# A change to a kernel

A Trainium2 kernel in raw Bass. Each change is traced through the code before it is run; then its result is given, and at the end why.

## The inputs

From the reference program:

~~~python
D_MODEL = 1024
BATCH = 1
SEQ = 256
DEPTH = 1
GRID_W = 64
MEM_LEN = 256
HG_HEADS = 8
HG_DIM = 128
HG_WIDTH = HG_HEADS * HG_DIM
HG_CHUNK = 64
NA_HEADS = 8
NA_DIM = 64
NA_WIDTH = NA_HEADS * NA_DIM
NA_KH = 8
NA_KW = 16
CA_HEADS = 4
CA_DIM = 128
CA_WIDTH = CA_HEADS * CA_DIM
N_BRANCH = 3
D_FF = 2816
CONV_W = 3
EPS = 1e-6
F_FLOOR = 1e-12
MASK_NEG = -1e30
IN_SIZES = (HG_WIDTH,) * 5 + (NA_WIDTH,) * 3 + (CA_WIDTH,) + (D_MODEL,) * N_BRANCH
IN_COLS = sum(IN_SIZES)
DEPTH_2 = 2
N_MIXERS = 2
N_RWKV_LAYERS = (DEPTH_2 + 1) // 2
N_GMLP_LAYERS = DEPTH_2 // 2
N_MEM = 256
RWKV_HEAD = 64
RWKV_HEADS = D_MODEL // RWKV_HEAD
LORA_DECAY = 64
LORA_AAA = 64
LORA_GATE = 160
GN_EPS = 64e-5
GMLP_CHUNK = 128
GMLP_WIDTH = 2 * D_MODEL
GMLP_GROUP_DIM = 128
GMLP_GROUPS = GMLP_WIDTH // GMLP_GROUP_DIM
XATTN_HEADS = 4
XATTN_HEAD_DIM = D_MODEL // XATTN_HEADS
RMS_EPS = 1e-6
_drawn_inputs = setup_inputs
def setup_inputs(seed=0):
    out = dict(first_inputs(seed))
    for name, value in second_inputs(seed + 1).items():
        if name != "x":
            out[name + "_2"] = value
    return out
def setup_inputs(seed=0):
    import zlib
    import numpy as np
    out = dict(_drawn_inputs(seed))
    spreads = {}
    factors = {'norm_mix': 3.487,
     'hg_gnorm': 4.847,
     'na_rpb': 3.557,
     'mem_norm': 8.0,
     'conv_b': 5.129,
     'mem_norm_2': 6.436,
     'xattn_norm_2': 8.0,
     'rwkv_w1_2': 4.467,
     'rwkv_w2_2': 4.595,
     'rwkv_k_k_2': 3.447,
     'rwkv_ln_b_2': 8.0,
     'gmlp_v_norm_2': 6.969,
     'ffn2_norm_2': 3.661,
     'gmlp_b_s_2': 2.883}
    for name, (base, spread) in spreads.items():
        noise = np.random.default_rng([zlib.crc32(name.encode()), seed]).standard_normal(out[name].shape)
        drawn = base * np.exp(spread * noise) if base else spread * noise
        out[name] = __import__('jax').numpy.asarray(drawn.astype(out[name].dtype))
    for name, factor in factors.items():
        out[name] = (out[name] * factor).astype(out[name].dtype)
    return out
~~~

## The kernel

This version passes the check below. Parts that the changes do not touch are left out, as marked.

~~~python
from contextlib import ExitStack
import numpy as np
import concourse.bass as bass
from concourse import mybir
F32 = mybir.dt.float32
F32R = mybir.dt.float32r
I32 = mybir.dt.int32
ALU = mybir.AluOpType
ACT = mybir.ActivationFunctionType
AX = mybir.AxisListType.X
P = 128
D = 1024
# ... lines 13 to 15 left out
FF = 2816
FIT = FF // 256
# ... lines 18 to 32 left out
BANKS = 4
# ... lines 34 to 88 left out
consts_in ones_in params_in first_in x_in mem_in mem_rest mem_root mem2_in bias_in bias_rest rows_in out_done piece_done high_done low_done op_high op_low u_evac
# ... lines 90 to 97 left out
rw_std rw_out fin_gain fin_log fin_inv fin_log2 fin_logs fin_std gm_vnorm gm_vstd gm_vout0 gm_vout1 gm_mask gm_mix gm_mixed gm_root gm_up
# ... lines 99 to 126 left out
def build(nc, a):
    ctx = ExitStack()
    with ctx:
        def sb(name, shape):
            return ctx.enter_context(nc.sbuf_tensor(name, shape, F32))
        t = Bag()
        def both(name, pages=1):
# ... lines 134 to 148 left out
        t.wl = [ctx.enter_context(nc.sbuf_tensor(f"wl{i}", [P, 1024], F32R)) for i in range(PIECE_SLOTS)]
        t.pages, t.page_r = both("pages", N_PAGES)
        t.page = [t.pages[:, i * FP:(i + 1) * FP] for i in range(N_PAGES)]
        t.const = sb("const", [P, N_CONST])
        t.param = sb("param", [P, N_PARAM + 2 * KT])
        t.rstd = sb("rstd", [P, T])
        t.stat = sb("stat", [P, 48])
        t.lb = sb("lb", [P, 48])
        t.pc = sb("pc", [P, KT * NCH])
        t.centre = sb("centre", [P, P])
        t.zrow = ctx.enter_context(nc.sbuf_tensor("zrow", [P, P], mybir.dt.bfloat16))
        t.ps = ctx.enter_context(nc.psum_tensor("ps", [P, 8, 512], F32))
        s = {n: ctx.enter_context(nc.semaphore(n)) for n in SEM_NAMES}
        s["raw_in"] = [ctx.enter_context(nc.semaphore(f"raw_in{i}")) for i in range(RAW_SLOTS)]
        block = ctx.enter_context(nc.Block())
        @block.sync
        def _(sp):
            load_program(sp, a, t, s)
        @block.tensor
        def _(pe):
            tensor_program(pe, t, s)
        @block.scalar
        def _(act):
            scalar_program(act, a, t, s)
        @block.vector
        def _(dve):
            vector_program(dve, t, s)
        @block.gpsimd
        def _(pool):
            pool_program(pool, t, s)
def cst(t, name, rows=P):
    return t.const[0:rows, CCOL[name]:CCOL[name] + 128]
def folded(t, name):
    return t.const[:, CCOL[name]:CCOL[name] + CH]
def par(t, name, i=0, n=1):
    c = PCOL[name] + i
    return t.param[:, c:c + n]
def tiles(ap, n=KT):
    return ap.rearrange("p (n t) -> p n t", n=n)
def load_program(sp, a, t, s):
    def load(n, slot, first=False):
        if not first:
            sp.wait_ge(s["low_done"], n * 2 - 2)
        src = a.stream[n] if isinstance(n, int) else a.stream[bass.ds(n, 1)].rearrange("a p n -> p (a n)")
        sp.dma_start(t.raw[slot][:], src).then_inc(s["raw_in"][slot], 16)
    half = FP // 2
    sp.dma_start(t.page[0][:, 0:half], a.mem_t[:, 0:half]).then_inc(s["mem_in"], 16)
    sp.dma_start(t.param[:, 0:N_PARAM], a.params).then_inc(s["params_in"], 16)
    sp.dma_start(t.raw[0][:, 0:half], a.stream[0][:, 0:half]).then_inc(s["first_in"], 16)
    sp.dma_start(t.page[0][:, half:FP], a.mem_t[:, half:FP]).then_inc(s["mem_rest"], 16)
    sp.dma_start(t.raw[0][:, half:FP], a.stream[0][:, half:FP]).then_inc(s["raw_in"][0], 16)
    sp.dma_start(t.const[:, 0:P], a.consts[:, 0:P]).then_inc(s["ones_in"], 16)
    load(1, 1, first=True)
    sp.dma_start(t.x[:], a.x_t).then_inc(s["x_in"], 16)
    sp.dma_start(t.const[:, P:N_CONST], a.consts[:, P:N_CONST]).then_inc(s["consts_in"], 16)
    def bias(n):
        row, h = n // NA_H, n % NA_H
        part = slice(NA_COLS * (1 - row % 2), NA_COLS * (2 - row % 2))
        dst = t.page[14 + row // 2][part, :].rearrange("p (h r c) -> p h r c", h=NA_H, r=4)
        sp.dma_start(dst[:, h], a.bias_window(h, row)).then_inc(s["bias_rest" if row // 2 else "bias_in"], 16)
    windows = T // NA_COLS * NA_H
    for k in range(windows // 2):
        load(RAW_SLOTS + k, k % RAW_SLOTS)
        for n in range(4 * (k - 4), min(4 * (k - 3), windows)) if k >= 4 else ():
            bias(n)
    rounds = N_BLK // RAW_SLOTS
    with sp.Fori(1 + windows // 2 // RAW_SLOTS, rounds) as i:
        for k in range(RAW_SLOTS):
            load(i * RAW_SLOTS + k, k)
    for n in range(rounds * RAW_SLOTS, N_BLK):
        load(n, n % RAW_SLOTS)
    for q in range(4):
        c = slice(q * 512, (q + 1) * 512)
        sp.wait_ge(s["norm_out"], KT * (len(PLAIN) - 1) + 2 * q + 2)
        sp.dma_start(a.out[:, c], t.h[:, c]).then_inc(s["out_done"], 16)
def tensor_program(pe, t, s):
    ps = t.ps
    def split_mm(out, w, act, start, stop, weights_move=False):
        for q, (x, y) in enumerate(((0, 0), (0, 1), (1, 0))):
# ... lines 228 to 233 stand in the diff
        return t.wh[i], t.wl[i]
    def bank_free(n):
        if not isinstance(n, int) or n >= BANKS:
            pe.wait_ge(s["u_evac"], n - (BANKS - 1))
    def up_piece(n, bank, b, hf, act, name=None, at_=None):
        if hf == 0:
            bank_free(n)
        w = piece(b, hf) if at_ is None else piece(*at_)
        for kk in range(4):
            k = 4 * hf + kk
            operand_part(name, k)
            for j in range(2):
                cols = slice(kk * 256 + j * P, kk * 256 + (j + 1) * P)
                mm = split_mm(ps[:, bank, j * T:(j + 1) * T], [x[:, cols] for x in w],
                              [x[:, k * T:(k + 1) * T] for x in act],
                              start=hf == 0 and j == 0 and kk == 0, stop=k == KT - 1)
        mm.then_inc(s["piece_done"], 1)
    def token_piece(n, bank, b, hf, act, name=None):
        if hf == 0:
            bank_free(n)
        w = piece(b, hf)
        for kk in range(4):
            k = 4 * hf + kk
            operand_part(name, k)
            for tb in range(TB):
                mm = split_mm(ps[:, bank, tb * 256:(tb + 1) * 256], [x[:, kk * 256:(kk + 1) * 256] for x in w],
                              [x[:, k * T + tb * P:k * T + (tb + 1) * P] for x in act],
                              start=hf == 0 and tb == 0 and kk == 0, stop=k == KT - 1, weights_move=True)
        mm.then_inc(s["piece_done"], 1)
    def up_block(n, bank, b, act, name=None, between=lambda: None):
        for hf in range(2):
            if hf:
                between()
            up_piece(n, bank, b, hf, act, name)
    def wide_block(n, bank, b, name=None, between=lambda: None):
        bank_free(n + 1)
        for hf in range(2):
            if hf:
                between()
            wh, wl = piece(b, hf)
            for run in ((0, 1), (2, 3)) if name and hf else (range(4),):
                for part in range(2):
                    for kk in run:
                        k = 4 * hf + kk
                        if part == 0:
                            operand_part(name, k)
                        for j in range(2):
                            cols = slice(kk * 256 + j * P, kk * 256 + (j + 1) * P)
                            if part == 0:
                                mm = pe.matmul(ps[:, bank + j, :], wh[:, cols], t.norm_r[:, 2 * k * T:2 * (k + 1) * T],
                                               start=k == 0, stop=False, skip_group_check=True)
                            else:
                                mm = pe.matmul(ps[:, bank + j, T:2 * T], wl[:, cols], t.sq_r[:, k * T:(k + 1) * T],
                                               start=False, stop=k == KT - 1, skip_group_check=True)
            mm.then_inc(s["piece_done"], 1)
    def token_block(n, bank, b, act, name=None):
        for hf in range(2):
            token_piece(n, bank, b, hf, act, name)
    def half_project(seg, act, first, count=2):
        for n in range(first, first + count):
            bank_free(SEG[seg] + n)
            w = piece(BLK[seg] + n // 2, n % 2)
            for j in range(2):
                for k in range(4):
                    mm = split_mm(ps[:, (SEG[seg] + n) % BANKS, j * T:(j + 1) * T],
                                  [x[:, k * 256 + j * P:k * 256 + (j + 1) * P] for x in w],
                                  [x[:, k * T:(k + 1) * T] for x in act], start=j == 0 and k == 0, stop=k == 3)
            mm.then_inc(s["piece_done"], 1)
    def project(seg, act, first=0, n=4, groups=1, token=False, name=None):
        n0, b0 = SEG[seg] + first, BLK[seg] + first
        body = token_block if token else up_block
        if groups > 1:
            with pe.Fori(0, groups) as i:
                for k in range(n):
                    body(i * n + (n0 + k), (n0 + k) % BANKS, At(i * n + (b0 + k), b0 + k), act)
            return
        for k in range(n):
            body(n0 + k, (n0 + k) % BANKS, b0 + k, act, None if k else name)
    def operand_part(name, k):
        if name and k % 2 == 0:
            pe.wait_ge(s["op_low"], 4 * OPERAND[name] + (k // 2 + 1))
    def operand(name):
        pe.wait_ge(s["op_low"], 4 * (OPERAND[name] + 1))
    def norm_sum(name):
        parts, bank = norm_partial(t, name), 6 if name == "mem2" else 4
        pe.wait_ge(s["norm_part"], 2 * NORM[name] + 2)
        pe.matmul(ps[:, bank, 0:T], cst(t, "ones"), parts[:, 0:T], start=True, stop=True).then_inc(s["norm_sum"], 1)
    def first_norm_sum(name):
        pe.wait_ge(s["fin_gain"], 3)
        pe.wait_ge(s["norm_sq"], 2 * NORM[name] + 2)
        for k in range(KT):
            mm = pe.matmul(ps[:, 5, 0:T], t.page[3][:, k * P:(k + 1) * P], t.page[12][:, k * T:(k + 1) * T],
                           start=k == 0, stop=k == KT - 1)
        mm.then_inc(s["fin_gain"], 1)
    norm_parts = (t.sq_r, t.h_r)
    def ffn(f, seg, name):
        n, b = SEG[seg], BLK[seg]
        def down(step, blk, buf):
            pe.wait_ge(s["hidden_ready"], step + (f * FIT + 1))
            hid = hidden_parts(t, buf)
            for k in range(2):
                w = piece(blk, k)
                for j in range(KT):
                    mm = split_mm(ps[:, 4 + j // 2, (j % 2) * T:(j % 2 + 1) * T], [x[:, j * P:(j + 1) * P] for x in w],
                                  [x[:, k * T:(k + 1) * T] for x in hid], start=False, stop=False)
                mm.then_inc(s["piece_done"], 1)
        def sums():
            norm_sum(name)
        up_block(n, n % BANKS, b, norm_parts, name)
        up_block(n + 1, (n + 1) % BANKS, b + 1, norm_parts, between=sums)
        pe.wait_ge(s["norm_var"], NORM[name] + 1)
        pe.wait_ge(s["zero_row"], 1)
        for bank in range(4, 8):
            pe.matmul(ps[:, bank, 0:1], t.zrow[:, :], t.zrow[:, 0:1], start=True, stop=True,
                      skip_group_check=True)
        trips = (FIT - 1) // 2
        with pe.Fori(0, trips - 1) as i:
            for k in range(2):
                r = b + 2 + 3 * k
                for j in range(2):
                    m = n + 2 + 2 * k + j
                    up_block(i * 4 + m, m % BANKS, At(i * 6 + (r + j), r + j), norm_parts)
                down(i * 2 + k, At(i * 6 + (r + 2), r + 2), k)
        r = b + 2 + 6 * (trips - 1)
        for j in range(4):
            m = n + 2 + j + 4 * (trips - 1)
            up_block(m, m % BANKS, r + j, norm_parts)
# ... lines 361 to 366 stand in the diff
            for k in range(2):
                mm = split_mm(ps[:, 4 + j // 2, (j % 2) * T:(j % 2 + 1) * T], [x[:, j * P:(j + 1) * P] for x in parts[k]],
                              [x[:, k * T:(k + 1) * T] for x in hid], start=False, stop=False)
            if j % 2:
                mm.then_inc(s["acc_done"], 1)
        pe.wait_ge(s["acc_done"], 4 * (f + 1))
        pe.sem_inc(s["piece_done"], 2)
    def swiglu(f, seg, name):
        n, b = SEG[seg], BLK[seg]
        def sums():
            if f == 1:
                norm_sum("mem2")
            norm_sum(name)
            if f == 1:
                first_norm_sum(name)
        for st in range(FIT):
            wide_block(n + 4 * st, n % BANKS, b + 2 * st, None if st else name)
            wide_block(n + 4 * st + 2, (n + 2) % BANKS, b + 2 * st + 1, between=(lambda: None) if st else sums)
        def down_part(w, entries):
            for low_part in range(2):
                for e in entries:
                    jj, k = divmod(e, HT)
                    for j in range(2):
                        cols, bank = slice(e % 4 * 256 + j * P, e % 4 * 256 + (j + 1) * P), down_bank(jj) + j
                        hid = hidden_tile(t, f, k)
                        if low_part:
                            mm = pe.matmul(ps[:, bank, T:2 * T], w[1][:, cols], hid[:, 0:T], start=False,
                                           stop=k == HT - 1, skip_group_check=True)
                        else:
                            mm = pe.matmul(ps[:, bank, :], w[0][:, cols], hid, start=k == 0, stop=False,
                                           skip_group_check=True)
            return mm
        pe.wait_ge(s["norm_var"], NORM[name] + 1)
        for p in range(HT):
            w = piece(b + 2 * FIT + p // 2, p % 2)
            if p == 0:
                pe.wait_ge(s["hidden_ready"], f * FIT + FIT - 2)
            if p == 4:
                pe.wait_ge(s["hidden_ready"], (f + 1) * FIT)
            quarter = 4 * p // HT
            if 4 * p % HT == 0 and quarter >= 2:
                pe.wait_ge(s["x_up"], 4 * f + quarter - 1)
            cut = (4 * p + 3) // HT * HT
            if 4 * p < cut:
                down_part(w, range(4 * p, cut))
                if cut // HT >= 2:
                    pe.wait_ge(s["x_up"], 4 * f + cut // HT - 1)
                mm = down_part(w, range(cut, 4 * p + 4))
            else:
                mm = down_part(w, range(4 * p, 4 * p + 4))
            mm.then_inc(s["piece_done"], 1)
    def attention(head, between, ahead):
        def scores(heads):
            made = [(g, head(g)) for g in heads]
            for g, a in made:
                if a.ready:
                    pe.wait_ge(s["u_evac"], a.ready)
            if heads[0] >= 2:
                pe.wait_ge(s["att_exp"], heads[-1] - 1)
            for qb in range(TB):
                for g, a in made:
                    mm = pe.matmul(ps[:, 4 + g % 2, qb * 256:(qb + 1) * 256], a.q[:, qb * P:(qb + 1) * P], a.k,
                                   start=True, stop=True)
            mm.then_inc(s["att_scores"], len(heads))
        def turn(g):
            pe.wait_ge(s["att_prob"], g + 1)
            if g >= 1:
                pe.wait_ge(s["att_turned_sb"], g)
            for qb in range(TB):
                for mb in range(TB):
                    mm = pe.transpose(ps[:, 6, mb * 256 + qb * P:mb * 256 + (qb + 1) * P],
                                      att_buf(t, g)[:, qb * 256 + mb * P:qb * 256 + (mb + 1) * P], cst(t, "ident"))
            mm.then_inc(s["att_turned"], 1)
        def mix(heads):
            made = [(g, head(g)) for g in heads]
            for g, a in made:
                if a.mix_ready:
                    pe.wait_ge(s["u_evac"], a.mix_ready)
            pe.wait_ge(s["att_turned_sb"], heads[-1] + 1)
            if heads[0] >= 1:
                pe.wait_ge(s["att_low"], heads[0])
            for mb in range(TB):
                for g, a in made:
                    mm = pe.matmul(ps[a.rows, 7, 0:T], a.v(mb), att_turned(t, g)[:, mb * T:(mb + 1) * T],
                                   start=mb == 0, stop=mb == TB - 1, skip_group_check=True)
# ... lines 452 to 494 left out
    for b in range(TB):
        pe.matmul(ps[:, 5, b:b + 1], norm_partial(t, "mem")[:, b * P:(b + 1) * P], cst(t, "ones")[:, 0:1],
                  start=b == 0, stop=True, skip_group_check=True)
# ... lines 498 to 505 left out
    project("w_in", norm_parts, n=16, name="mix0")
    def value_blocks(first_scores):
        project("w_in", norm_parts, first=16, n=1, token=True)
        first_scores()
        project("w_in", norm_parts, first=17, n=1, token=True)
    def projection_piece(k):
        at_ = WOVEN + k // 2
        n = SEG["w_in"] + at_
        (token_piece if 20 <= at_ < 24 else up_piece)(n, n % BANKS, BLK["w_in"] + at_, k % 2, norm_parts)
    attention(branch_head, projection_piece, value_blocks)
    def branch_project(m):
        half_project("na_o", (t.work_r[:, 0:half], t.work_r[:, half:FP]), 2 * m)
    def scores_free(i):
        if i < 4:
            if i == 3:
                pe.wait_ge(s["att_low"], NA_H + CA_H)
            return
        last = i - 4 if i < 16 else 2 * i - 19
        if last < 4:
            pe.wait_ge(s["hg_taken"], last + 1)
        else:
            pe.wait_ge(s["hg_kept"], last - 3)
    def step_scores(i):
        level, hh = HG_STEPS[i]
        keys, queries = hg_buf(t, i)
        if level == "same":
            pe.wait_ge(s["hg_ksum"], 1)
            pe.wait_ge(s["u_evac"], SEG["w_in"] + 12)
            keys, queries = (t.page[n][:, hh * 1024:(hh + 1) * 1024] for n in (2, 0))
        else:
            pe.wait_ge(s["hg_gh"], i - 1)
        scores_free(i)
        for j in range(8):
            at_ = j // 2 * T + j % 2 * P
            if level == 128:
                other = j // 2 * T + (1 - j % 2) * P
                mm = pe.matmul(ps[:, hg_bank(i) + j // 4, (j % 4) * P:(j % 4 + 1) * P], keys[:, at_:at_ + P],
                               queries[:, other:other + P], start=True, stop=True)
                continue
            for par in range(2):
                k_, q_ = at_ + par * CH, at_ + (1 - par if level == CH else par) * CH
                mm = pe.matmul(ps[par * CH:(par + 1) * CH, hg_bank(i), j * CH:(j + 1) * CH], keys[:, k_:k_ + CH],
                               queries[:, q_:q_ + CH], start=True, stop=True)
        mm.then_inc(s["hg_sc"], 1)
    for i in range(len(HG_STEPS)):
        at_ = step_block(i)
        if at_ == 40:
            pe.wait_ge(s["att_low"], NA_H + CA_H)
            branch_project(0)
        elif at_:
            project("w_in", norm_parts, first=at_, n=1)
        if i == len(HG_STEPS) - 1:
            branch_project(1)
        step_scores(i)
    pe.wait_ge(s["hg_joined"], 1)
    for h in range(HG_H):
        if h % 4 == 0:
            pe.wait_ge(s["hg_taken"], 5 + h // 4)
        for qb in range(TB):
            for b in range(TB):
                kept = (t.page[14] if b == qb else t.page[12])[:, (h * 2 + b) * P:(h * 2 + b + 1) * P]
                mm = pe.matmul(ps[:, 4 + h // 2, (h % 2) * T + qb * P:(h % 2) * T + (qb + 1) * P],
                               t.page[1][:, b * D + h * HG_D:b * D + (h + 1) * HG_D], kept, start=b == 0, stop=b == 1)
        if h % 2:
            mm.then_inc(s["hg_av"], 1)
    cross = tuple(t.page_r[5][:, c:c + half] for c in (0, half))
    half_project("ca_o", cross, 0, 1)
    for q in range(4):
        pe.wait_ge(s["hg_sq"], q + 1)
        pe.matmul(ps[:, 4 + q, :], cst(t, "ones"), t.page[6][:, q * 512:(q + 1) * 512],
                  start=True, stop=True).then_inc(s["hg_var"], 1)
    half_project("ca_o", cross, 1, 3)
    project("hg_o", (t.page_r[6], t.page_r[13]), name="hg")
    project("w_out", (t.page_r[11], t.page_r[10]), name="merged")
    ffn(0, "ffn0", "ffn0")
    swiglu(1, "ffn1", "ffn1")
    mem2 = (t.page_r[5], t.page_r[6])
    project("mem2_k", mem2, n=1, name="mem2")
    norm_sum("mix1")
    project("mem2_k", mem2, first=1, n=3)
# ... lines 586 to 591 stand in the diff
        w = piece(b, hf)
        for kk in range(4):
            k = 4 * hf + kk
            for bank, name, part in ((4, "rw_w", 0), (5, "rw_a", 0), (6, "rw_g", 1)):
                cols = slice(kk * 256 + part * P, kk * 256 + (part + 1) * P)
                mm = split_mm(ps[:, bank, 0:T], [x[:, cols] for x in w],
                              [x[:, k * T:(k + 1) * T] for x in mix_parts(t, name)], start=k == 0, stop=k == KT - 1)
        mm.then_inc(s["piece_done"], 1)
    w = piece(b + 1, 0)
    for k in range(KT):
        mm = split_mm(ps[:, 7, 0:T], [x[:, k * P:(k + 1) * P] for x in w],
                      [x[:, k * T:(k + 1) * T] for x in mix_parts(t, "rw_g")], start=k == 0, stop=k == KT - 1)
    mm.then_inc(s["piece_done"], 1)
    def read_block(k):
        n, b = SEG["rw_r"] + k, BLK["rw_r"] + 1 + k
        for hf in range(2):
            at_ = (BLK["rw_r"] + hf, 1 - hf) if k == 0 else (b, hf)
            up_piece(n, n % BANKS, b, hf, mix_parts(t, "rw_r"), None if k else "rw_r", at_)
    read_block(0)
    operand("lora")
    w = piece(BLK["rw_r"] + 1, 1)
    for which in range(2):
        for j in range(KT):
            if which and j % 2 == 0:
                pe.wait_ge(s["lora_out"], j // 2 + 1)
            mm = split_mm(ps[:, 4 + j // 2, (j % 2) * T:(j % 2 + 1) * T], [x[:, j * P:(j + 1) * P] for x in w],
                          [x[:, which * T:(which + 1) * T] for x in inner], start=True, stop=True)
            if j % 2:
                mm.then_inc(s["lora_mm"], 1)
    pe.wait_ge(s["lora_mm"], 8)
    pe.sem_inc(s["piece_done"], 1)
    read_block(1)
    for q in range(4):
        pe.wait_ge(s["rw_kk2"], q + 1)
        if q == 0:
            pe.wait_ge(s["lora_out"], 8)
        pe.matmul(ps[:, 4 + q, :], cst(t, "head_ones"), t.page[13][:, q * 512:(q + 1) * 512],
                  start=True, stop=True).then_inc(s["rw_kksum"], 1)
    read_block(2)
    read_block(3)
    w = (*piece(BLK["lora2"], 0), *piece(BLK["lora2"], 1))
    for j in range(KT):
        if j % 2 == 0:
            pe.wait_ge(s["rw_kkfloor"], j // 2 + 1)
        for c in range(2):
            mm = split_mm(ps[:, 4 + j // 2, (j % 2) * T:(j % 2 + 1) * T], [x[:, j * P:(j + 1) * P] for x in w[2 * c:2 * c + 2]],
                          [x[:, (2 + c) * T:(3 + c) * T] for x in inner], start=c == 0, stop=c == 1)
    mm.then_inc(s["piece_done"], 2)
    project("mem2_v", mem2, n=1, token=True)
    for q in range(4):
        if q == 0:
            pe.wait_ge(s["rw_bonus_in"], 1)
            pe.wait_ge(s["lora_out"], 9)
        pe.matmul(ps[:, 4 + q, :], cst(t, "head_ones"), t.work[:, q * 512:(q + 1) * 512],
                  start=True, stop=True).then_inc(s["rw_bonus_sum"], 1)
    project("mem2_v", mem2, first=1, n=2, token=True)
    def turn_tokens(q):
        src = (t.page[4], t.page[11], t.page[9])[q // 4]
        b, c0 = q % 4 // 2, q % 2 * 4
        if q == 0:
            pe.wait_ge(s["rw_dec"], 1)
        if q == 8:
            pe.wait_ge(s["u_evac"], SEG["rw_v"] + 4)
            pe.wait_ge(s["rw_centre"], 1)
        if q < 4:
            pe.wait_ge(s["rw_bonus_sb"], q + 1)
        else:
            pe.wait_ge(s["rw_t_sb"], q - 3)
        for c in range(4):
            made = ps[:, 4 + q % 4, c * P:(c + 1) * P]
            tokens = src[:, (c0 + c) * T + b * P:(c0 + c) * T + (b + 1) * P]
            if q >= 8:
                mm = pe.matmul(made, tokens, t.centre[:], start=True, stop=True)
            else:
                mm = pe.transpose(made, tokens, cst(t, "ident"))
        mm.then_inc(s["rw_t"], 1)
    project("rw_v", mix_parts(t, "rw_v"), n=2, name="rw_v")
    for q in range(8):
        turn_tokens(q)
# ... lines 671 to 686 left out
        bank = 4 * (g % 2) + 2
# ... lines 688 to 698 left out
        bank = 4 * (g % 2)
# ... lines 700 to 714 left out
        bank, level, inv = 4 * (g % 2), rw_level(t, g), rw_inverse(t, g)
# ... lines 716 to 721 left out
        bank, y, inv = 4 * (g % 2) + 2, rw_product(t, g), rw_inverse(t, g)
# ... lines 723 to 734 left out
        bank, y, inv = 4 * (g % 2) + 2, rw_product(t, g), rw_inverse(t, g)
# ... lines 736 to 755 left out
    def next_level(g0, before, lv, second=invert_z):
# ... lines 757 to 784 left out
    def value_part(n_, c, e, start):
        par, b = n_ % 2, n_ // 2
        return pe.matmul(ps[home(c, par), 2 * (c // 4) + e, rhs_at(n_, c)], unit(RW_M(t), c, e, b)[rows[par]],
                         vt[rows[par], token_cols(b, c, e)], start=start, stop=False, skip_group_check=True)
# ... lines 789 to 793 left out
                        for p in range(2):
                            mm = value_part(2 * b + par, 4 * p + 2 * h + (p ^ phase), par ^ turn,
                                            phase == 0 and b == 0 and h == 0)
        return mm
    def key_part(n_, p):
        po, b = rows[n_ % 2], n_ // 2
        for c in stream(p):
            for e in range(2):
                at_ = c % 4 * CH
                pe.matmul(ps[rows[e], 5 + 2 * p, at_:at_ + CH], kt_[po, token_cols(b, c, e)], vt[po, token_cols(b, c, e)],
                          start=at_ == 0, stop=False, skip_group_check=True)
    def stream(p):
        return range(4 * p, 4 * p + 4)
    def state_part(n_, p):
        par, b = n_ % 2, n_ // 2
        pe.wait_ge(s[f"rw_s{p}"], n_)
        for c in stream(p):
            tok = halves(c, b)[par]
            for e in range(2):
                mm = pe.matmul(ps[home(c, par), 2 * p + e, rhs_at(n_, c)], A[rows[e], tok],
                               rw_state(t, n_)[rows[e], c * CH:(c + 1) * CH], start=False, stop=True,
                               skip_group_check=True)
        mm.then_inc(s[f"rw_rhs{p}"], 1)
    def solve(n_, p):
        par, b = n_ % 2, n_ // 2
        pe.wait_ge(s[f"rw_rhs_sb{p}"], n_ + 1)
        for h in range(2):
            for e in range(2):
                for odd in range(2):
                    c = 4 * p + 2 * h + odd
                    at_, out_ = p * 256 + e * P + h * CH, 256 + (2 * e + h) * CH
                    mm = pe.matmul(ps[rows[par], 4 + 2 * p + odd, out_:out_ + CH], rw_turned(t, c, e, b)[home(c, par)],
                                   rw_rhs(t)[home(c, par), at_:at_ + CH], start=not odd or n_ == NCH - 1, stop=True,
                                   skip_group_check=True)
        mm.then_inc(s[f"rw_u{p}"], 1)
    def push(n_, p):
        par, b = n_ % 2, n_ // 2
        pe.wait_ge(s[f"rw_u_sb{p}"], n_ + 1)
        for c in stream(p):
            for e in range(2):
                at_ = c % 4 * CH
                mm = pe.matmul(ps[rows[e], 5 + 2 * p, at_:at_ + CH], bt[rows[par], token_cols(b, c, e)],
                               usb[rows[par], used(b, c, e)], start=False, stop=True, skip_group_check=True)
        mm.then_inc(s[f"rw_ds{p}"], 1)
    begun = set()
    def read(n_, c, e, left, right):
        key = (c // 2, e)
        at_ = c % 2 * T + n_ * CH
        mm = pe.matmul(ps[rows[e], c // 2, at_:at_ + CH], left, right, start=key not in begun, stop=False,
                       skip_group_check=True)
        begun.add(key)
        return mm
    def read_tokens(half_, turn):
        for b in range(TB):
            for source, matrix in ((vt, RW_RK(t)), (usb, RW_RB(t))):
                for c in range(2):
                    for e in range(2):
                        for par in range(2):
                            c_ = 4 * half_ + c + 2 * (par ^ turn)
                            cols = token_cols(b, c_, e) if source is vt else used(b, c_, e)
                            mm = read(2 * b + par, c_, e, source[rows[par], cols], unit(matrix, c_, e, b)[rows[par]])
        return mm
    def read_state(n_):
        for c in range(KT):
            for e in range(2):
                mm = read(n_, c, e, rw_state(t, n_)[rows[e], c * CH:(c + 1) * CH],
                          R[rows[e], halves(c, n_ // 2)[n_ % 2]])
        return mm
    pe.wait_ge(s["rw_masked"], KT // 2)
    pe.wait_ge(s["rw_zt_sb"], inv_at(2, last) + 1)
    value_parts(0).then_inc(s["rw_phase"], 1)
    pe.wait_ge(s["rw_zt_sb"], inv_at(3, last) + 1)
    for p in range(2):
        key_part(0, p)
    pe.wait_ge(s["rw_phase"], 1)
    value_parts(1).then_inc(s["rw_phase"], 1)
    for n_ in range(NCH):
        for p in range(2):
            if n_ > 0:
# ... lines 873 to 883 stand in the diff
    pe.wait_ge(s["rw_masked"], 3 * (KT // 2))
    for p in range(2):
        pe.wait_ge(s[f"rw_u_sb{p}"], NCH)
    pe.wait_ge(s["rw_turn"], 1)
    for half_ in range(2):
        read_tokens(half_, 0).then_inc(s["rw_turn"], 1)
    for half_ in range(2):
        pe.wait_ge(s["rw_turn"], 2 + half_)
        read_tokens(half_, 1).then_inc(s["rw_yt"], 1)
    for q in range(4):
# ... lines 894 to 899 stand in the diff
        def scores(h):
            pe.wait_ge(s["u_evac"], SEG[f"xq{i}"] + h + 1)
            for qb in range(TB):
                for c in range(2):
                    cols = (2 * h + c) * T
                    mm = pe.matmul(ps[:, memory_bank(i, "score", h), qb * 256:(qb + 1) * 256], t.page[0][:, cols + qb * P:cols + (qb + 1) * P],
                                   t.page[14][:, cols:cols + T], start=c == 0, stop=c == 1)
            mm.then_inc(s["att_scores"], 1)
        def turn(h):
            pe.wait_ge(s["att_prob"], g0 + h + 1)
            if h >= 2:
                pe.wait_ge(s["att_turned_sb"], g0 + h - 1)
            for qb in range(TB):
                for mb in range(TB):
                    mm = pe.transpose(ps[:, memory_bank(i, "turned", h), mb * 256 + qb * P:mb * 256 + (qb + 1) * P],
                                      memory_probs(t, h)[:, qb * 256 + mb * P:qb * 256 + (mb + 1) * P], cst(t, "ident"))
            mm.then_inc(s["att_turned"], 1)
        def mix(h):
            pe.wait_ge(s["att_turned_sb"], g0 + h + 1)
            if h >= 2:
                pe.wait_ge(s["att_low"], g0 + h - 1)
            for c in range(2):
                for mb in range(TB):
                    at_ = mb * D + h * XA_D + c * P
                    mm = pe.matmul(ps[:, memory_bank(i, "out", h), c * T:(c + 1) * T], t.page[15][:, at_:at_ + P],
                                   memory_turned(t, h)[:, mb * T:(mb + 1) * T], start=mb == 0, stop=mb == TB - 1)
            mm.then_inc(s["att_out"], 1)
        return scores, turn, mix
    def memory_attention(i, name):
        project(f"xq{i}", norm_parts, n=1, name=name)
        project(f"xq{i}", norm_parts, first=1, n=1)
        norm_sum(name)
        project(f"xq{i}", norm_parts, first=2, n=1)
        scores, turn, mix = memory_heads(i)
        scores(0)
        project(f"xq{i}", norm_parts, first=3, n=1)
        scores(1)
        scores(2)
        turn(0)
        scores(3)
        for h in range(1, XA_H):
            turn(h)
            mix(h - 1)
        mix(XA_H - 1)
        for k in range(4):
            n = SEG[f"xo{i}"] + k
            bank_free(n)
            for hf in range(2):
                w = piece(BLK[f"xo{i}"] + k, hf)
                for kk in range(4):
                    c = 4 * hf + kk
                    if k == 0 and c % 2 == 0:
                        pe.wait_ge(s["att_low"], NA_H + CA_H + XA_H * i + c // 2 + 1)
                    for j in range(2):
                        mm = split_mm(ps[:, n % BANKS, j * T:(j + 1) * T],
                                      [x[:, kk * 256 + j * P:kk * 256 + (j + 1) * P] for x in w],
                                      [t.page_r[q][:, c * T:(c + 1) * T] for q in (2, 1)],
                                      start=c == 0 and j == 0, stop=c == KT - 1)
                mm.then_inc(s["piece_done"], 1)
    memory_attention(0, "x0")
    swiglu(2, "ffn2", "ffn2")
    swiglu(3, "ffn3", "ffn3")
    project("gm_u", norm_parts, n=2, name="mix2")
    pe.wait_ge(s["norm_part"], 2 * NORM["mix2"] + 2)
    for b in range(TB):
        pe.matmul(ps[:, 5, b:b + 1], norm_partial(t, "mix2")[:, b * P:(b + 1) * P], cst(t, "ones")[:, 0:1],
                  start=b == 0, stop=True, skip_group_check=True)
    norm_sum("mix2")
    project("gm_v", norm_parts, groups=2, token=True)
    def mix_quarters(qs):
        for q in qs:
            mix_pair(q)
    def mix_pair(q):
        if q % 2 == 0:
            pe.wait_ge(s["gm_vout0"], q // 2 + 1)
            pe.wait_ge(s["gm_vout1"], q // 2 + 1)
        if q >= 4:
            pe.wait_ge(s["gm_mixed"], q - 3)
        for j in range(4):
            g, b = 2 * q + j // 2, j % 2
# ... lines 980 to 1017 left out
def ends(st):
    return isinstance(st, int) and st == FIT - 1
def last_down(f):
    return BLK[f"ffn{f}"] + 3 * FIT - 1
# ... lines 1022 to 1030 left out
    both = t.page_r[page][:, st % 2 * 4 * T:(st % 2 + 1) * 4 * T].rearrange("p (k a t) -> p k a t", a=2, t=T)
# ... lines 1032 to 1133 left out
def norm_table(t, s):
# ... lines 1135 to 1137 left out
    rows = {
        "mem": (t.page[0], (s["mem_in"], 16, 0), ("mem_norm", 0), t.page[1]),
        "mix0": (x, (s["x_in"], 16, 0), ("norm_mix", 0), low),
        "ffn0": (x, (s["u_evac"], seg["w_out"] + 2, 2), ("norm_ffn", 0), h),
# ... lines 1142 to 1144 left out
        "x0": (x, (s["u_evac"], seg["rw_o"] + 2, 2), ("xattn_norm_2", 0), h),
        "ffn2": (x, (s["u_evac"], seg["xo0"] + 2, 2), ("ffn2_norm_2", 0), h),
        "ffn3": (x, (s["x_up"], 8 + 2, 2), ("ffn1_norm_2", 8), h),
        "mix2": (x, (s["x_up"], 12 + 2, 2), ("mix_norm_2", 8), low),
        "x1": (x, (s["u_evac"], seg["gm_o"] + 2, 2), ("xattn_norm_2", 8), h),
        "ffn4": (x, (s["u_evac"], seg["xo1"] + 2, 2), ("ffn2_norm_2", 8), h),
# ... lines 1151 to 1157 left out
def scalar_program(act, a, t, s):
    ps = t.ps
# ... lines 1160 to 1185 left out
    def norm_squares(name, dst, halves=(0, 1)):
        i = NORM[name]
        src, (sem, first, step), _, _ = norms[name]
# ... lines 1189 to 1226 left out
    def late_quarter(name, q):
        src, (sem, first, step), gain, _ = norms[name]
# ... lines 1229 to 1243 left out
    def take(n, bank, b, dst, func=ACT.Copy):
# ... lines 1245 to 1248 left out
        f(dst, src, func).then_inc(s["u_evac"], 1)
# ... lines 1250 to 1337 left out
    for k in range(2):
# ... lines 1339 to 1342 left out
        act.wait_ge(s["u_evac"], n)
# ... lines 1344 to 1347 left out
        ins.then_inc(s["u_evac"], 1)
    def take_sigmoids(at_):
# ... lines 1350 to 1354 left out
        f(t.page[2 + d][:, c], ps[:, n % BANKS, :], ACT.Sigmoid, scale=-1.0).then_inc(s["u_evac"], 1)
# ... lines 1356 to 1433 left out
    for i in range(len(HG_STEPS)):
# ... lines 1435 to 1442 left out
        if i == len(HG_STEPS) - 2:
            act.wait_ge(s["u_evac"], SEG["w_in"] + 40)
# ... lines 1445 to 1478 left out
    def hidden_high(fi, st, k):
        act.wait_ge(s["hidden_made"], st + (fi * FIT + 1))
        f(hidden_parts(t, k)[0], t.work[:, k * 512:(k + 1) * 512], ACT.Copy).then_inc(s["hidden_high"], 1)
    def ffn(fi, seg, early, late, prev=None, end=lambda *step: None):
        b = BLK[seg]
        trips = (FIT - 1) // 2
# ... lines 1485 to 1529 left out
    def conv_middle(st, tile, k, half):
        act.wait_ge(s["u_evac"], st * 2 + (SEG["ffn0"] + half + 1))
# ... lines 1532 to 1550 left out
    def swiglu(fi, seg, prev=None, first=3, then=None):
# ... lines 1552 to 1556 left out
        def hidden_high(st):
            act.wait_ge(s["hidden_made"], st + (fi * FIT + 1))
            f(hidden_pair(t, fi, st)[0], tiles(t.work[:, st % 2 * 512:(st % 2 + 1) * 512], 2),
              ACT.Copy).then_inc(s["hidden_high"], 1)
        for st in range(FIT):
# ... lines 1562 to 1571 left out
            act.wait_ge(s["gate_scaled"], st + ((fi - 1) * FIT + 1))
# ... lines 1573 to 1576 left out
        d = b + 2 * FIT
        for k in range(FIT - 1):
# ... lines 1579 to 1617 left out
    def take_read(k):
        n = SEG["rw_r"] + k
        act.wait_ge(s["piece_done"], 2 * (BLK["rw_r"] + 1 + k) + (1 if k == 0 else 2))
        f(t.page[7][:, k * 512:(k + 1) * 512], ps[:, n % BANKS, :], ACT.Copy).then_inc(s["u_evac"], 1)
# ... lines 1622 to 1712 left out
    for q in range(4):
# ... lines 1714 to 1717 left out
        f(t.page[2][:, c], t.page[2][:, c], ACT.Exp, scale=-0.5).then_inc(s["rw_std"], 1)
# ... lines 1719 to 1770 left out
    def gate_gelu(k):
        c = slice(k * 512, (k + 1) * 512)
        act.wait_ge(s["u_evac"], (SEG["gm_u"] + k if k < 2 else SEG["gm_w"] + k - 2) + 1)
# ... lines 1774 to 1777 left out
    for k in range(8):
# ... lines 1779 to 1784 left out
        ins.then_inc(s["u_evac"], 1)
        act.wait_ge(s["u_evac"], n + 1)
# ... lines 1787 to 1818 left out
def vector_program(dve, t, s):
    ps = t.ps
# ... lines 1821 to 1867 left out
    def norm_scale(name, rstd=None):
        src, _, gain, dst = norms[name]
# ... lines 1870 to 1881 left out
    def late_quarters(name, quarters):
        src, _, gain, _ = norms[name]
# ... lines 1884 to 1902 left out
    def residual(seg, first=0, n=4, then=None):
        for k in range(first, first + n):
# ... lines 1905 to 1911 left out
            tt(t.x[:, c], ps[:, n_ % BANKS, :], t.x[:, c], ALU.add).then_inc(s["u_evac"], 1)
# ... lines 1913 to 2007 left out
    for k in range(2):
        dve.wait_ge(s["piece_done"], 2 * (BLK["mem_k"] + k) + 2)
        tt(t.page[10][:, k * 512:(k + 1) * 512].rearrange("p (n t) -> p n t", n=2),
           ps[:, (SEG["mem_k"] + k) % BANKS, :].rearrange("p (n t) -> p n t", n=2),
           mem2_rstd(t).unsqueeze(1).broadcast_to([P, 2, T]), ALU.mult).then_inc(s["u_evac"], 1)
# ... lines 2013 to 2019 left out
    def forget(d):
        dve.wait_ge(s["u_evac"], SEG["w_in"] + 4 * (d + 1))
# ... lines 2022 to 2126 left out
    def gated(m):
        seg, gate = (("na_o", 8), ("ca_o", 9))[m // 2]
        dve.wait_ge(s["att_gates"], m // 2 + 1)
        for k in (m % 2 * 2, m % 2 * 2 + 1):
# ... lines 2131 to 2134 left out
            tt(dst[:, c], ps[:, n % BANKS, :], t.page[gate][:, c], ALU.mult).then_inc(s["u_evac"], 1)
            dve.wait_ge(s["u_evac"], n + 1)
# ... lines 2137 to 2186 left out
    for k in range(4):
# ... lines 2188 to 2191 left out
        tt(t.work[:, c], ps[:, n % BANKS, :], t.page[2][:, c], ALU.mult).then_inc(s["u_evac"], 1)
        dve.wait_ge(s["u_evac"], n + 1)
# ... lines 2194 to 2198 left out
    def hidden(fi, st, k, make, between=lambda: None):
# ... lines 2200 to 2204 left out
        dve.wait_ge(s["hidden_high"], st + (fi * FIT + 1))
# ... lines 2206 to 2221 left out
    def ffn(fi, seg, early, step, links, prev=None, end=lambda st, k: None):
        trips = (FIT - 1) // 2
# ... lines 2224 to 2270 left out
    def conv_scale(st, k, half):
        dve.wait_ge(s["piece_done"], 2 * BLK["ffn0"] + 2 + 2 * half if isinstance(st, int) and st == 0
                    else st * 6 + (2 * BLK["ffn0"] + 2 * half - 2 * ends(st)))
        scaled(t.page[13][:, k * 1024 + half * 512:k * 1024 + (half + 1) * 512],
               ps[:, (SEG["ffn0"] + 2 * k + half) % BANKS, :].rearrange("p (n t) -> p n t", n=2),
               2).then_inc(s["u_evac"], 1)
# ... lines 2277 to 2298 left out
    def swiglu(fi, seg, prev=None, then=None, after=lambda q: None):
        n0, b = SEG[seg], BLK[seg]
        late_norm(seg, prev)
        def whole(out, bank, done):
# ... lines 2303 to 2305 left out
            dve.sem_inc(s["u_evac"], 2)
        for st in range(FIT):
            k, done = st % 2, 2 * ((fi - 1) * FIT + st)
# ... lines 2309 to 2322 left out
            dve.wait_ge(s["gate_ready"], st + ((fi - 1) * FIT + 1))
# ... lines 2324 to 2328 left out
            dve.wait_ge(s["hidden_high"], st + (fi * FIT + 1))
            tt(low_, tiles(plain, 2), high_.bitcast(F32), ALU.subtract).then_inc(s["hidden_ready"], 1)
        d = b + 2 * FIT
# ... lines 2332 to 2338 left out
        for k in range(FIT - 1):
# ... lines 2340 to 2391 left out
    dve.wait_ge(s["u_evac"], SEG["rw_k"] + 4)
# ... lines 2393 to 2435 left out
    dve.wait_ge(s["u_evac"], SEG["rw_r"] + 4)
# ... lines 2437 to 2472 left out
    for g0 in range(0, KT // 2, 2):
# ... lines 2474 to 2487 left out
        if g0 == 0:
            dve.wait_ge(s["rw_bonus_sb"], 4)
            dve.wait_ge(s["u_evac"], SEG["rw_v"] + 4)
# ... lines 2491 to 2509 left out
        dve.tensor_copy(used_pairs(t, po, b, 0), made_pairs(t, po, 0)).then_inc(s["rw_u_sb0"], 1)
# ... lines 2511 to 2524 left out
    def normed(q):
        c = slice(q * 512, (q + 1) * 512)
        dve.wait_ge(s["rw_std"], q + 1)
# ... lines 2528 to 2567 left out
    def memory_attention(i, then, prev=None):
# ... lines 2569 to 2571 left out
        def query(k):
# ... lines 2573 to 2575 left out
            scaled(t.page[0][:, k * 512:(k + 1) * 512],
                   ps[:, (SEG[f"xq{i}"] + k) % BANKS, :].rearrange("p (n t) -> p n t", n=2),
                   2).then_inc(s["u_evac"], 1)
# ... lines 2579 to 2588 left out
    def gate_half(k):
        n, b = (SEG["gm_u"] + k, BLK["gm_u"] + k) if k < 2 else (SEG["gm_w"] + k - 2, BLK["gm_w"] + k - 2)
        dve.wait_ge(s["piece_done"], 2 * b + 2)
        scaled(t.pages[:, k * 512:(k + 1) * 512],
               ps[:, n % BANKS, :].rearrange("p (n t) -> p n t", n=2), 2).then_inc(s["u_evac"], 1)
# ... lines 2594 to 2633 left out
    for q in range(4):
# ... lines 2635 to 2639 left out
        tt(t.x[:, c], ps[:, (SEG["gm_o"] + q) % BANKS, :], t.x[:, c], ALU.add).then_inc(s["u_evac"], 1)
# ... lines 2641 to 2649 left out
def pool_program(pool, t, s):
    for col, value in ((COL_EPS, EPS), (COL_GN_EPS, GN_EPS)):
        pool.memset(t.stat[:, col:col + 1], value)
    pool.memset(t.zrow[:], 0.0).then_inc(s["zero_row"], 1)
# ... lines 2654 to 2722 left out
def ffn_blocks(up, down, gated=True):
    a, b = k_blocks(up[:, :FF]), k_blocks(up[:, FF:])
    if gated:
        c = down.reshape(HT, P, 4, 256).transpose(2, 0, 1, 3).reshape(FIT, 8, P, 256)
        return [x for pair in zip(a, b) for x in pair] + list(c.transpose(0, 2, 1, 3).reshape(FIT, P, 2048))
    c = list(down.reshape(FIT, 2, P, D).transpose(0, 2, 1, 3).reshape(FIT, P, 2 * D))
    blocks = [a[0], b[0]]
    for k in range(1, FIT):
# ... lines 2731 to 2733 left out
def weight_stream(i):
# ... lines 2735 to 2763 left out
    for name, _, n in SEGMENTS:
# ... lines 2765 to 2767 left out
def param_table(i):
    cols = [i[name].reshape(-1, P).T for name, _ in PARAMS]
    assert [c.shape[1] for c in cols] == [n for _, n in PARAMS]
# ... lines 2771 to 2798 left out
~~~

## The check

Each version is built for the chip and then run in the instruction-level simulator with its race detector on. The run must end, and the outputs must be finite and agree with the reference within bounds. A version can fail by a data race, a semaphore race, a deadlock, NaN or inf, wrong values, a read of memory that it has not written, or a refusal by the build. The simulator fills memory that was never written with NaN and refuses most reads of bytes that still belong to an earlier tile.

## Change 1, to the kernel above

~~~diff
--- before.py
+++ after.py
@@ -228,6 +228,9 @@
             left, right = (act[y], w[x]) if weights_move else (w[x], act[y])
             mm = pe.matmul(out, left, right, start=start and q == 0, stop=stop and q == 2, skip_group_check=True)
         return mm
+    def idle_products(bank, count):
+        for _ in range(count):
+            pe.matmul(ps[:, bank, 0:P], t.zrow[:], t.zrow[:], start=True, stop=True, skip_group_check=True)
     def piece(b, hf):
         pe.wait_ge(s["low_done"], b * 2 + (hf + 1))
         i = (2 * block0(b) + hf) % PIECE_SLOTS
@@ -361,6 +364,9 @@
         for k in range(2):
             down(2 * (trips - 1) + k, r + 4 + k, k)
         last = b + 3 * FIT - 1
+        ended = n + 2 * FIT
+        pe.wait_ge(s["u_evac"], ended - 2)
+        idle_products((ended - 3) % BANKS, 32)
         pe.wait_ge(s["hidden_ready"], (f + 1) * FIT)
         parts, hid = (piece(last, 0), piece(last, 1)), hidden_parts(t, 0)
         for j in range(KT):
@@ -586,6 +592,7 @@
     project("rw_k", mix_parts(t, "rw_k"), name="rw_k")
     project("mem2_u", mem2, n=1, token=True)
     b, inner = BLK["lora"], (t.inner_r, t.work_r)
+    idle_products(7, 36)
     for name in ("rw_w", "rw_a", "rw_g"):
         operand(name)
     for hf in range(2):
@@ -873,11 +880,14 @@
                 state_part(n_, p)
             if 0 < n_ < NCH - 1:
                 key_part(n_, p)
+        idle_products(4, 5)
         for p in range(2):
             solve(n_, p)
         if n_ < NCH - 1:
+            idle_products(4, 5)
             for p in range(2):
                 push(n_, p)
+            idle_products(4, 5)
     for n_ in range(1, NCH):
         mm = read_state(n_)
     mm.then_inc(s["rw_turn"], 1)
@@ -894,6 +904,8 @@
         pe.wait_ge(s["rw_sq"], q + 1)
         pe.matmul(ps[:, 4 + q, :], cst(t, "head_ones"), t.sq[:, q * 512:(q + 1) * 512],
                   start=True, stop=True).then_inc(s["rw_var"], 1)
+    pe.wait_ge(s["rw_std"], 1)
+    idle_products(4, 30)
     project("rw_o", (t.page_r[10], t.page_r[7]), name="rw_o")
     def memory_heads(i):
         g0 = NA_H + CA_H + XA_H * i
~~~

### Trace

1. Hunks in order.
- H1 adds `idle_products(bank, count)`: matmuls of `t.zrow` by `t.zrow` into `ps[:, bank, 0:P]`, `start=True`.
- H2, in `ffn`: a wait `u_evac >= ended - 2`, then 32 products on bank `(ended - 3) % BANKS`.
- H3: 36 products on bank 7 before the lora operands.
- H4: 5 products on bank 4 before `solve`, before `push` and after `push`.
- H5: a wait `rw_std >= 1`, then 30 products on bank 4.

2. H1. Both operands are bf16 [128, 128] in SBUF and the output is 128 fp32 columns of one bank, which is legal. `pool.memset(t.zrow[:], 0.0)` increments `zero_row`, and `ffn` has `pe.wait_ge(s["zero_row"], 1)` ahead of every new call. Each product zeroes columns 0:128 on all partitions. The Trainium skill, "PSUM — Partial Sum Buffer", states that a first matmul clears the written-bits of the whole bank on the quadrants written, that matmul writes land in issue order, and that two engines on one bank and quadrant collide whatever the columns.

3. H2. FIT = 2816 // 256 = 11, trips = 5, `ended` = n + 22. The up blocks are n, n+1, then n+2..n+17 in four loop trips, then n+18..n+21. The bank belongs to block n+19. `bank_free(m)` waits for `u_evac >= m - 3` to free block m-4, so count x means blocks up to x-1 are evacuated. The new wait is n+20, which covers n+19. Can it be met? `piece_done` for n+19 was issued earlier, so yes. Is n+20 a count that different increments can fill? `conv_scale` on the vector engine is the printed incrementer for this segment, and `bank_free(SEG["ffn1"] + 1)`-style waits use the same counts. The next writer of that bank starts with `start=k == 0`. The accumulators are in banks 4..7 and stay untouched.

4. H3. The printed earlier uses of bank 7 are `down_bank(jj) + j` in `swiglu(1)`, whose evacuation signals `x_up`. Is the tensor engine behind that read? `norm_sum("mix1")` waits on `norm_part`, and `project("rw_k", ..., name="rw_k")` waits on `op_low` for operands derived from the updated x. The norm covers all of x, so all four quarters were read out. Whether any other reader uses bank 7 lies in lines left out. The later write to bank 7 has `start=k == 0` over 0:T, so the zeros are overwritten.

5. H4, users of bank 4. `value_part` and `state_part` write `2 * p + e`, banks 0..3. `key_part` and `push` write `5 + 2 * p`, banks 5 and 7. `solve` writes `4 + 2 * p + odd`: p=0 gives banks 4 and 5, p=1 gives 6 and 7. Its columns are `256 + (2 * e + h) * CH`, that is 256..511 with CH = 64. The zeros at 0:128 do not reach those values. For bank 4, odd = 0 gives `start=True, stop=True`, so cleared bits do not matter. No wrong value follows.

6. H4, order against the reader of bank 4, with NCH = 4.
- Trip 0: `solve(0, 0)` increments `rw_u0` to 1. That releases the evacuation `dve.tensor_copy(used_pairs(t, po, b, 0), made_pairs(t, po, 0)).then_inc(s["rw_u_sb0"], 1)`.
- The tensor engine continues with `solve(0, 1)` and then the second `idle_products(4, 5)`.
- The wait `rw_u_sb0 >= n_ + 1` sits inside `push(0, 0)`, after those products.
- So five writes to bank 4, on all four quadrants, have no order against the vector copy of stream 0's results. Trips 1 and 2 repeat this, and trip 3 skips it.
- The body of `made_pairs` is left out, but stream 0's solve output lies in banks 4 and 5 by the printed index.
- The bytes are disjoint, 0:128 against 256:512. By the collision rule in step 2 this is still a bank conflict, and no printed line closes it.

7. H4, other calls. The products after `push` follow `rw_u_sb0 >= n_ + 1` and are ordered. The products before `solve(n_)` for n_ ≥ 1 follow that same wait from trip n_-1. For n_ = 0 they come before the `rw_rhs_sb0` wait, after `rw_zt_sb >= inv_at(3, last) + 1` and `rw_masked`. The earlier readers of bank 4 (`4 * (g % 2)`) are in omitted lines.

8. H5. `rw_std` counts the scalar Exp on `t.page[2][:, c]`, one for each q. Count 1 is quarter 0, whose sums are in bank 4 (`4 + q`). The lines that read the bank before the Exp are left out. The increment can occur because `rw_var` for q = 0 was issued earlier, so there is no deadlock.

9. Weighing. H2 is closed by its `u_evac` wait. H3 and H5 show no fault in the printed lines. The middle call of H4 writes bank 4 between the `rw_u0` increment and the `rw_u_sb0` wait on three trips. That pair is unordered on every schedule. The values should survive, so the outcome depends on the conflict being judged by bank, which the listed failures include. The forecast is a PSUM bank conflict, first met at n_ = 0.

Verdict before the run: it fails with a data race (chance of passing: 27 in 100).

### Result

The version failed with a data race.

~~~text
PsumBankConflict: PSUM bank conflict (core 0): DVE READ(ps) and the earlier PE WRITE(ps) both use PSUM bank 4, partitions 0-31, and nothing orders them: the earlier instruction is PE instruction #8286 and engine DVE is only synchronized with PE instructions through #8273.
Prior Instruction I-7977 :  PE Matmult out=[dt.float32@ps_set+2048:[[4096, 128], [1, 128]]] in=[dt.bfloat16@zrow_set:[[128, 128], [1, 128]], dt.bfloat16@zrow_set:[[128, 128], [1, 128]]] start_tensor_calc=True stop_tensor_calc=True tile_size=(128, 128) tile_position=(0, 0) 
Current Instruction I-19399 : DVE TensorCopy wait:S[rw_u0]>=1 out=[dt.float32@pages_set+8192:[[32768, 64], [64, 2], [128, 4], [1, 64]]] in=[dt.float32@ps_set+2304:[[4096, 64], [512, 2], [1, 256]]]  update:S[rw_u_sb0]++1
~~~

## Trying a fix

Step 6 names this fault. PE #8286 is the prior write, at ps element 2048, bank 4; the DVE copy waits only on `rw_u0>=1`, which covers PE through #8273. The products need `rw_u_sb0` first; `push(n_, 0)` supplies that wait, so they belong between the two pushes.

~~~diff
--- before.py
+++ after.py
@@ -885,7 +885,8 @@
             solve(n_, p)
         if n_ < NCH - 1:
-            idle_products(4, 5)
             for p in range(2):
                 push(n_, p)
+                if p == 0:
+                    idle_products(4, 5)
             idle_products(4, 5)
     for n_ in range(1, NCH):
~~~

The five products now follow the wait `rw_u_sb0 >= n_ + 1`, which the copy out of banks 4 and 5 increments, and stream 1 reads banks 6 and 7. All products remain and no count changes, so no deadlock is added. H2 and H3 come before the failing products and raised no conflict. H5 on bank 4 rests on left-out readers before `rw_std`, the main remaining risk. Chance of passing: 85 in 100.

The patched version passed the check.

The pass confirms that `rw_u_sb0` orders the five products after the vector copy; the version was not run on a chip. The patch cures the fault and keeps every product. It gives up filling the interval between `solve` and the `rw_u_sb0` wait: these five products now stand between the pushes. That stream 1's readers use banks 6 and 7 rests on left-out lines, though `solve` writes there.

## Why change 1 failed

The deciding rule comes from the message and the Trainium skill, "PSUM — Partial Sum Buffer": two engines on one bank and quadrant must be ordered, even on disjoint columns. Before the change, the tensor engine wrote only banks 6 and 7 between `solve(n_, 0)` and the `rw_u_sb0` wait in `push`.

On a chip (not run), an overlap in time raises the collision error and can corrupt the copy, by the same skill page.

The trace in hindsight. Step 6 decided it, and the run met the conflict where that step placed it. Step 4 is wrong in one point: the body of `down_bank` is left out, and printed lines such as the `ffn` accumulators (`4 + j // 2`) and `ps[a.rows, 7, 0:T]` use bank 7 earlier. Step 6 rested on the omitted `made_pairs`; the message confirms banks 4 and 5, columns 256 to 511. CH = 64 and NCH = 4 were assumed, not printed. The message settles step 9's doubt: disjoint columns still count as a conflict. Step 9's remark that the values should survive does not hold on a chip where the two accesses overlap in time. Steps 4, 7 and 8 rested on left-out readers. The patched version keeps the bank 7 call, the calls before `solve` and after `push`, and the call after the `rw_std` wait, and the check accepts them together.

To carry over. When filler matmuls are added on a PSUM bank, check that every access of another engine to that bank on the same quadrants is ordered before or after them. For a reader that is already released, the wait for its completion must come before the filler; disjoint columns give no protection. If sums on the same quadrants of the bank are still to be added to, the filler must not clear their written-bits.
